# A change to a kernel

A Trainium2 kernel in raw Bass. Each change is traced through the code before it is run; then its result is given, and at the end why.

## The inputs

From the reference program:

~~~python
D_MODEL = 1024
BATCH = 1
SEQ = 2048
DEPTH = 1
PLE_DIM = 256
HEAD_DIM = 64
N_ATTN_HEADS = 8
ATTN_WIDTH = N_ATTN_HEADS * HEAD_DIM
DILATED_BRANCHES = ((128, 1), (512, 4), (2048, 16))
ATTN_BLOCK = 128
N_REL_BUCKETS = 32
REL_MAX_DISTANCE = 2048
SGU_GROUPS = 4
SGU_GROUP_WIDTH = 64
SGU_WIDTH = SGU_GROUPS * SGU_GROUP_WIDTH
SGU_CHUNK = 128
SSM_GROUP_CH = 16
SSM_WIDTH = 256
SSM_GROUPS = SSM_WIDTH // SSM_GROUP_CH
SSM_STATE = 64
MIX_WIDTH = ATTN_WIDTH + SGU_WIDTH + SSM_WIDTH
IN_WIDTH = 3 * ATTN_WIDTH + 2 * SGU_WIDTH + SSM_WIDTH
D_FF = 2816
FFN_CONV = 3
EPS = 1e-6
NEG_INF = -1e30
kernel_name = "hybrid_dilated_sgu_s5_block"
~~~

The reference program's inputs, by name, type and shape:

~~~text
x: float32 [1, 2048, 1024]
p: float32 [1, 1, 2048, 256]
rel_bias: float32 [32, 8]
norm_attn_g: float32 [1, 1024]
w_in: float32 [1, 1024, 2304]
sgu_ln_g: float32 [1, 256]
sgu_ln_b: float32 [1, 256]
sgu_w: float32 [1, 4, 128, 128]
sgu_b: float32 [1, 4, 128]
ssm_a_re: float32 [1, 16, 64]
ssm_a_im: float32 [1, 16, 64]
ssm_log_dt: float32 [1, 16]
ssm_b_re: float32 [1, 16, 64, 16]
ssm_b_im: float32 [1, 16, 64, 16]
ssm_c_re: float32 [1, 16, 16, 64]
ssm_c_im: float32 [1, 16, 16, 64]
ssm_d: float32 [1, 256]
ssm_glu_w: float32 [1, 256, 256]
ssm_glu_b: float32 [1, 256]
branch_norm_g: float32 [1, 1024]
w_out: float32 [1, 1024, 1024]
norm_ffn_g: float32 [1, 1024]
ffn_w_up: float32 [1, 1024, 5632]
ffn_conv_w: float32 [1, 3, 5632]
ffn_conv_b: float32 [1, 5632]
ffn_w_down: float32 [1, 2816, 1024]
norm_ple_g: float32 [1, 1024]
ple_w_gate: float32 [1, 1024, 1024]
ple_w_proj: float32 [1, 256, 1024]
final_norm_g: float32 [1024]
~~~

## The kernel

This version passes the check below. Parts that the changes do not touch are left out, as marked.

~~~python
from contextlib import ExitStack
import numpy as np
import concourse.bass as bass
from concourse import mybir
F32 = mybir.dt.float32
F32R = mybir.dt.float32r
I32 = mybir.dt.int32
ALU = mybir.AluOpType
ACT = mybir.ActivationFunctionType
AX = mybir.AxisListType
P = 128
EPS = 1e-6
DMA = 16
BANK = 512
# ... lines 15 to 19 left out
class RowsAhead:
    def __init__(self, nc, keep, tiles):
        self.mean_sq = keep.sb("ahead_mean_sq", [P, tiles])
        self.loaded, self.mean_ready = keep.sems("ahead_loaded", tiles), keep.sem("ahead_mean_ready")
        self.h1_stored, self.h1_last_stored = keep.sems("h1_stored", 2), keep.sem("h1_last_stored")
        self.tiles, self.rows = tiles, None
# ... lines 26 to 34 stand in the diff
        return ((q[0:HEAD, toks], qk_hi[pair][rows, toks]), (q[HEAD:P, toks], qk_lo[pair][rows, toks]),
                (k_hi[0:HEAD, toks], qk_hi[pairs + pair][rows, toks]), (k_hi[HEAD:P, toks], qk_hi[pairs + pair][rows, toks]),
                (k_lo[0:HEAD, toks], qk_lo[pairs + pair][rows, toks]), (k_lo[HEAD:P, toks], qk_lo[pairs + pair][rows, toks]))
class MixAhead:
    def __init__(self, nc, st, at, groups, gw, KC, pieces):
        self.at, taken = at, at
        def tile(name, shape):
            nonlocal taken
            t = st.over(f"ahead_{name}", [P] + shape, F32, taken)
# ... lines 44 to 48 left out
        self.part = tile("part", [pieces, PAIR])
# ... lines 50 to 52 left out
        self.z_loaded = st.sems("z_loaded_ahead", 2)
        self.groups = groups
class FinishAhead:
    def __init__(self, nc, keep, KC, D, W, row, p_row, gain):
        self.at = at = -(-nc.sbuf_base // LINE) * LINE
# ... lines 58 to 61 left out
        self.row = keep.over("row_ahead", [P, W], F32, at + 18 * piece)
        self.held, self.embed_at, self.D = 20 * piece, at + 12 * piece, D
        self.row_src, self.p_src, self.gain = row, p_row, gain
        self.g_in_loaded, self.w_hi_ready, self.w_lo_ready = (keep.sem(n) for n in ("g_in_loaded", "gate_hi_ready", "gate_lo_ready"))
        self.row_loaded, self.h2_stored, self.h2_last_stored = (keep.sem(n) for n in ("row_loaded", "h2_stored", "h2_last_stored"))
class Stage:
# ... lines 68 to 76 left out
    def sb(self, name, shape, dt=F32, align=32):
        return self.stack.enter_context(self.nc.sbuf_tensor(f"{self.name}_{name}", shape, dt, align_bytes=LINE if dt == F32R else align))
    def over(self, name, shape, dt, offset):
        return self.nc.alloc_sbuf_tensor_at(f"{self.name}_{name}", shape, dt, offset=offset)
    def banks(self, n=8):
        return [self.stack.enter_context(self.nc.psum_tensor(f"{self.name}_bank{i}", [P, BANK], F32)) for i in range(n)]
    def sem(self, name):
        self.semaphores.append(self.nc.alloc_semaphore(name=f"{self.name}_{name}"))
        return self.semaphores[-1]
    def sems(self, name, n):
        return [self.sem(f"{name}{i}") for i in range(n)]
# ... lines 88 to 90 left out
def chunk_loads(stage, name, tile, w):
    loaded = stage.sems(f"{name}_loaded", w.shape[0] // P)
    return [(tile[:, k, 0:w.shape[1]], w[k * P:(k + 1) * P, :], loaded[k]) for k in range(w.shape[0] // P)]
def normalise_and_transpose(nc, name, src, gain, hi, lo, ident, tokens, loads_ahead=()):
# ... lines 95 to 99 left out
    with Stage(nc, name) as st:
# ... lines 101 to 107 left out
        tile_loaded = st.sems("tile_loaded", GROUPS * TILES)
# ... lines 109 to 130 left out
        def _(pool):
            pool.dma_start(g[:, :], gain.rearrange("(k p) -> p k", p=P), allow_slow_non_contiguous=True).then_inc(gain_loaded, DMA)
            pool.wait_ge(tile_loaded[GROUPS * TILES - 1], DMA)
            for part, src, loaded in loads_ahead:
                pool.dma_start(part, src).then_inc(loaded, DMA)
# ... lines 136 to 202 left out
BRANCHES = ((128, 1), (512, 4), (2048, 16))
HEAD = 64
ROW = HEAD + 2
PAIR = 2 * ROW
LEAST, SUM = (0, PAIR - 1), (1, PAIR - 2)
PAIR_VALUES = slice(2, PAIR - 2)
BUCKETS = 32
BAND = 384
def bucket_table():
    table = np.zeros((BUCKETS + 1, len(BRANCHES), BAND), np.float32)
    half = BUCKETS // 2
# ... lines 214 to 228 left out
def column_of(branch, block):
    dil = BRANCHES[branch][1]
    chunk, residue = divmod(block, dil)
    return residue * (BRANCHES[2][0] // dil) + chunk * P
def attention(nc, qk_hi, qk_lo, v, bands, bands_stored, partial, stored, head_ahead, u_channels, u_ahead, u_loaded, ident):
    T = qk_hi.shape[2]
    PAIRS = qk_hi.shape[0] // 2
    NB = len(BRANCHES)
    BL = T // P
    HEADS = 2 * PAIRS
    units = attention_units()
    UH = len(units)
    branch_end = [max(n for n, u in enumerate(units) if u[0] == b) + 1 for b in range(NB)]
    branch_start = [0] + branch_end[:-1]
    blocks_to = [0]
    for _ in range(HEADS):
        for u in units:
            blocks_to.append(blocks_to[-1] + u[2])
    U = HEADS * UH
# ... lines 248 to 270 stand in the diff
        vals_loaded = st.sems("vals_loaded", NB)
        scored, maxed, exp_ready = st.sem("scored"), st.sem("maxed"), st.sem("exp_ready")
        turned, turned_copied = st.sem("turned"), st.sem("turned_copied")
        summed, summed_copied = st.sem("summed"), st.sem("summed_copied")
        part = st.sb("part", [P, NB, BL, PAIR])
        assert nc.sbuf_base - NB * BL * PAIR * 4 >= PART_AT, (nc.sbuf_base, NB * BL * PAIR * 4)
        assert nc.sbuf_base <= SSM_AT, nc.sbuf_base
        block = st.block()
# ... lines 279 to 284 stand in the diff
            return (j * (NB - 1) + b) * PARTS - BESIDE
        def by_distance(b, n, j):
            dil = BRANCHES[b][1]
            return spread[b - 1][n].rearrange("p (r c) -> p r c", r=dil), near[j % 2][n].rearrange("p (c r) -> p r c", r=dil)
        @block.sync
        def _(sp):
            def load_head(j):
                if j >= 2:
                    sp.wait_ge(scored, (j - 2) * UH + branch_end[0])
                    sp.wait_ge(spread_ready, spread_through(j - 2, NB - 1))
# ... lines 295 to 320 stand in the diff
                if pair:
                    sp.wait_ge(summed, pair_done(pair - 1, b))
                cols = slice(pair * P, (pair + 1) * P)
                dst = vals[:, b, :, PAIR_VALUES]
                if b == 0:
                    sp.dma_start(dst, v[:, cols].rearrange("(n p) d -> p n d", p=P)).then_inc(vals_loaded[b], DMA)
                elif b == 1:
                    for c in range(4):
                        sp.dma_start(dst[:, 4 * c:4 * c + 4], v[c * BANK:(c + 1) * BANK, cols].rearrange("(p r) d -> p r d", r=4)).then_inc(vals_loaded[b], DMA)
                else:
                    sp.dma_start(dst, v[:, cols].rearrange("(p r) d -> p r d", r=BL)).then_inc(vals_loaded[b], DMA)
            def store(pair, b):
                sp.wait_ge(summed_copied, pair_done(pair, b))
                cols = slice(pair * PAIR, (pair + 1) * PAIR)
                src = part[:, b]
                if b == 0:
                    sp.dma_start(partial[0, :, cols].rearrange("(n p) d -> p n d", p=P), src).then_inc(stored[b], DMA)
                elif b == 1:
                    for c in range(4):
                        sp.dma_start(partial[1, c * BANK:(c + 1) * BANK, cols].rearrange("(p r) d -> p r d", r=4),
# ... lines 341 to 352 stand in the diff
                pair, h = divmod(j, 2)
                for b in range(NB):
                    if h == 1:
                        store(pair, b)
                        if pair + 1 < PAIRS:
                            load_vals(pair + 1, b)
                    if b == 0:
# ... lines 360 to 362 left out
                            load_u()
                        if h == 0 and pair + 1 < PAIRS:
                            load_bias(pair + 1)
        @block.gpsimd
        def _(pool):
# ... lines 368 to 376 stand in the diff
                    for n in (1, 2, 0):
                        if j or b > 1 or n == 0:
                            nc.gpsimd.tensor_copy(*by_distance(b, n, j)).then_inc(spread_ready, 1)
        @block.tensor
        def _(pe):
# ... lines 382 to 398 stand in the diff
                for m in range(count):
                    at = m * (2 * P if prev else P)
                    blk = first + m
                    blocks = 1 if prev or at + 2 * P > BANK else 2
                    width = 2 * P if prev else blocks * P
# ... lines 404 to 412 left out
                    pe.matmul(out, queries, keys(k_hi), start=True, stop=False)
                    mm = pe.matmul(out, queries, keys(k_lo), start=False, stop=True)
                mm.then_inc(scored, 1)
            def turn(n):
                j, b, first, count, prev = place(n)
# ... lines 418 to 423 left out
            def weigh(n):
                j, b, first, count, prev = place(n)
# ... lines 426 to 433 left out
                back = BRANCHES[b][1]
                for m in range(count):
                    out = sum_bank[n % 2][:, m * ROW:(m + 1) * ROW]
                    parts = [(2 * m, first + m - back), (2 * m + 1, first + m)] if prev else [(m, first + m)]
                    for at, (piece, blk) in enumerate(parts):
                        mm = pe.matmul(out, expsT[:, n % 2, piece * P:(piece + 1) * P],
                                       vals[:, b, blk, h * ROW:(h + 1) * ROW], start=(at == 0), stop=(at == len(parts) - 1))
                mm.then_inc(summed, 1)
            for n in range(U + RING + 1):
                if n < U:
                    score(n)
                if 0 <= n - RING < U:
                    turn(n - RING)
                if 0 <= n - RING - 1 < U:
                    weigh(n - RING - 1)
        @block.vector
        def _(dve):
            def bias_and_max(n):
                j, b, first, count, prev = place(n)
# ... lines 453 to 463 stand in the diff
                if n >= RING:
                    dve.wait_ge(exp_ready, blocks_to[n - RING + 1])
                for m in range(count):
                    nc.vector.tensor_tensor_reduce(
                        scores[:, n % RING, m * width:(m + 1) * width], score_bank[n % 3][:, m * width:(m + 1) * width],
                        bias[pair % 2][:, h, b, 2 * P - width:2 * P], -0.125, 3e38, ALU.add, ALU.min,
                        part[:, b, first + m, LEAST[h]:LEAST[h] + 1]).then_inc(maxed, 1)
            def copy_turned(n):
                j, b, first, count, prev = place(n)
                width = count * (2 * P if prev else P)
                dve.wait_ge(turned, n + 1)
                if n >= 2:
                    dve.wait_ge(summed, n - 1)
# ... lines 477 to 484 stand in the diff
                if 0 <= n - RING < U:
                    copy_turned(n - RING)
        @block.scalar
        def _(act):
            def exponential(n):
                j, b, first, count, prev = place(n)
# ... lines 491 to 495 left out
                for m in range(count):
                    nc.scalar.activation(exps[:, n % RING, m * width:(m + 1) * width], scores[:, n % RING, m * width:(m + 1) * width],
                                         ACT.Exp, bias=part[:, b, first + m, LEAST[h]:LEAST[h] + 1], scale=-1.0).then_inc(exp_ready, 1)
            def copy_summed(n):
                j, b, first, count, prev = place(n)
                h = j % 2
                act.wait_ge(summed, n + 1)
                nc.scalar.copy(part[:, b, first:first + count, 1 + h * ROW - h:ROW + h * ROW - h],
# ... lines 504 to 511 stand in the diff
                if 0 <= n - RING - 1 < U:
                    copy_summed(n - RING - 1)
class Chain:
    def __init__(self, engine, done, per_step=0, i=0, n=0):
        self.engine, self.done, self.base, self.n = engine, done, i * per_step, n
# ... lines 517 to 519 left out
    def __call__(self, instruction):
        instruction.then_inc(self.done, 1)
        self.n += 1
        self.engine.wait_ge(self.done, self.base + self.n)
STATE = 64
CH = 16
L = 8
# ... lines 527 to 545 left out
        Q, at = self.Q, SSM_AT
# ... lines 547 to 554 left out
        self.B, self.C = (home.rearrange("p (a q c) -> p a q c", a=2, q=Q) for home in (b_home, c_home))
# ... lines 556 to 655 left out
        V, Q, M, C, B, Ba, Ca, powers, b_factor, ct, step = (
            self.nc.vector, self.Q, self.M, self.C, self.B, self.Ba, self.Ca, self.powers, self.b_factor, self.ct, self.step)
# ... lines 658 to 705 left out
def project_in(nc, x, gain, w_in, qk_hi, qk_lo, z, u_channels, rel_bias, bias_table, bias_lines, bands, bands_stored, parameters, head_ahead, ident):
    T, D = x.shape
    KC = D // P
    TILES = BANK // P
    G = T // BANK
    QK = qk_hi.shape[0] * P
    WIDE = 2 * P
    NH, NB = rel_bias.shape[1], len(BRANCHES)
# ... lines 714 to 717 left out
    NBLK = len(columns)
    units_to = [0]
# ... lines 720 to 722 left out
    U = units_to[-1]
# ... lines 724 to 726 left out
    with Stage(nc, "in") as st:
# ... lines 728 to 731 left out
        RING = 4
# ... lines 733 to 735 left out
        mean_sq, rms, rstd = (st.sb(n, [P, G, TILES]) for n in ("mean_sq", "rms", "rstd"))
        g_cols = st.sb("gain", [P, KC])
        w_raw = [st.sb(f"w{s}", [P, KC, WIDE]) for s in range(2)]
        result = st.sb("result", [P, RING, BANK])
        lookup = st.sb("lookup", [BUCKETS + 1, NB, BAND])
        spare = st.over("spare", [P, NB * BAND], F32, nc.sbuf_base - NB * BAND * 4)
        per_head = st.sb("per_head", [BUCKETS + 1, NH])
        bias_rows = st.sb("bias_rows", [NH, NB, BAND])
        bank = st.banks()
        product_bank, turn_bank, spare_bank = bank[0:RING], bank[RING:RING + 2], bank[RING + 2:]
        x_loaded = st.sems("x_loaded", TILES)
        gain_loaded = st.sem("gain_loaded")
        w_loaded = st.sems("w_loaded", 2)
        w_hi_ready, w_lo_ready = st.sem("w_hi_ready"), st.sem("w_lo_ready")
        mean_ready, eps_added, rms_ready, rstd_ready, rows_scaled = (
            st.sem(n) for n in ("mean_ready", "eps_added", "rms_ready", "rstd_ready", "rows_scaled"))
# ... lines 752 to 758 stand in the diff
        parameters.allocate(st, spare_bank[0], rows.rearrange("p t d -> p (t d)"), squares[:, 0, 0:2 * P], spare[:, 0:2 * P])
        assert nc.sbuf_base <= SSM_AT, nc.sbuf_base
        bias_bank = [spare_bank[0], spare_bank[1], product_bank[RING - 1]]
        def blocks():
            for g in range(G):
                for b in range(NBLK):
                    yield g, b, g * NBLK + b
        def units_of(B):
            return range(units_to[B], units_to[B + 1])
        is_qk = [columns[B % NBLK] < QK for B in range(G * NBLK) for _ in units_of(B)]
        is_u = [columns[B % NBLK] == U_COLS for B in range(G * NBLK) for _ in units_of(B)]
        qk_to = [0]
        for u in range(U):
            qk_to.append(qk_to[-1] + is_qk[u])
        def stores_through(u):
            return sum(2 if is_qk[v] else 1 for v in range(u % RING, u + 1, RING)) * DMA
        @block.sync
        def _(sp):
# ... lines 777 to 779 left out
            def load_w(B):
                first = columns[B % NBLK]
                sp.dma_start(w_raw[B % 2][:, :, :], w_chunks[:, :, first:first + WIDE]).then_inc(w_loaded[B % 2], DMA)
            def spread_bands(h):
                sp.dma_start(bands[h].rearrange("b (r j) -> b r j", j=BAND),
                             bias_lines[h].unsqueeze(1).to_broadcast([NB, P, BAND])).then_inc(bands_stored, DMA)
            def store(u, first, g, n):
                r = u % RING
                if is_qk[u]:
                    chunk, toks = first // P + n, slice(g * BANK, (g + 1) * BANK)
                    sp.wait_ge(result_hi_ready, qk_to[u] + 1)
                    sp.dma_start(qk_hi[chunk][:, toks], result_hi[:, r, :].bitcast(F32)).then_inc(stored[r], DMA)
                    sp.wait_ge(result_lo_ready, qk_to[u] + 1)
                    sp.dma_start(qk_lo[chunk][:, toks], result_lo[:, r, :].bitcast(F32)).then_inc(stored[r], DMA)
                elif is_u[u]:
                    sp.wait_ge(copied, u + 1)
                    sp.dma_start(u_channels[n * P:(n + 1) * P, :, g * (BANK // L):(g + 1) * (BANK // L)],
                                 result[:, r, :].rearrange("p (l m) -> p l m", l=L)).then_inc(stored[r], DMA)
                else:
# ... lines 799 to 810 stand in the diff
            sp.dma_start(lookup[:, :, :], bias_table).then_inc(bias_loaded, DMA)
            sp.wait_ge(ones_set, 1)
            sp.dma_start(per_head[0:BUCKETS, :], rel_bias).then_inc(bias_loaded, DMA)
            load_w(1)
            parameters.load(sp)
            sp.wait_ge(bias_copied, NB)
            sp.dma_start(bias_lines, bias_rows[:, :, :]).then_inc(lines_stored, DMA)
            for g, b, B in blocks():
                if B + 2 < G * NBLK:
                    sp.wait_ge(w_lo_ready, B + 1)
                    load_w(B + 2)
                if b == 0 and g + 1 < G:
                    sp.wait_ge(transposed, (g + 1) * KC)
                    load_x(g + 1)
                if B == (G - 1) * NBLK:
                    sp.wait_ge(mean_ready, G * TILES)
                    parameters.load_b(sp)
                if B == 1:
                    sp.wait_ge(lines_stored, DMA)
                if 1 <= B <= NH:
                    spread_bands(B - 1)
# ... lines 832 to 840 stand in the diff
                n = g * TILES + t
                act.wait_ge(x_loaded[t], (g + 1) * DMA)
                if n >= 2:
                    act.wait_ge(mean_ready, n - 1)
                nc.scalar.activation(squares[:, n % 2], rows[:, t], ACT.Square, scale=D ** -0.5,
# ... lines 846 to 852 left out
            def split_w(B):
                act.wait_ge(w_loaded[B % 2], (B // 2 + 1) * DMA)
                if B >= 2:
                    act.wait_ge(product_ready, units_to[B - 1])
                nc.scalar.copy(w_hi[B % 2][:, :, :], w_raw[B % 2][:, :, :]).then_inc(w_hi_ready, 1)
            def evict(u):
                r = u % RING
                width = BANK if is_qk[u] else WIDE
                if u >= RING:
                    act.wait_ge(stored[r], stores_through(u - RING))
# ... lines 863 to 893 left out
        def _(dve):
# ... lines 895 to 911 left out
            for b in range(NB):
                dve.wait_ge(looked_up, b + 1)
                nc.vector.tensor_copy(bias_rows[:, b, :], bias_bank[b][0:NH, 0:BAND]).then_inc(bias_copied, 1)
# ... lines 915 to 924 left out
        def _(pe):
# ... lines 926 to 952 left out
            pe.wait_ge(bias_loaded, 2 * DMA)
            for b in range(NB):
                pe.matmul(bias_bank[b][0:NH, 0:BAND], per_head[:, :], lookup[:, b, :], start=True, stop=True).then_inc(looked_up, 1)
            pe.wait_ge(lo_written, KC)
            pe.wait_ge(bias_copied, NB)
# ... lines 958 to 986 left out
def state_space(nc, U, u_loaded, p, parameters, mix, ident, loads_ahead, part_stored, part_stores, mix_ahead, mix_ahead_loads):
    _, G, M = U.shape
    T, W = M * L, G * CH
# ... lines 990 to 992 left out
    with Stage(nc, "ssm") as st:
# ... lines 994 to 1011 left out
        stored = mix_ahead.ssm_stored
# ... lines 1013 to 1024 left out
        def _(sp):
# ... lines 1026 to 1032 left out
            for part, src, loaded in loads_ahead:
                sp.dma_start(part, src).then_inc(loaded, DMA)
            for stored_part, count in zip(part_stored, part_stores):
                sp.wait_ge(stored_part, count)
            for tile, src, loaded in mix_ahead_loads:
                sp.dma_start(tile, src, allow_slow_non_contiguous=True).then_inc(loaded, DMA)
            for h in range(HM):
                for l in range(0, L, 4):
                    sp.wait_ge(out_ready, h * L + l + 4)
                    sp.dma_start(mix_view[:, h, l:l + 4], Y[:, h, l:l + 4]).then_inc(stored, DMA)
        @block.gpsimd
        def _(pool):
# ... lines 1045 to 1052 left out
            nc.gpsimd.tensor_tensor(d_diag[:, :, :], ident[0:CH, 0:CH].unsqueeze(1).to_broadcast([CH, G, CH]),
                                    d_cols[:, :].unsqueeze(2).to_broadcast([CH, G, CH]), ALU.mult).then_inc(d_spread, 1)
# ... lines 1055 to 1124 left out
        def _(act):
# ... lines 1126 to 1128 left out
            for q in range(Q):
                if q == 2:
                    act.wait_ge(k_done, 1)
                    for e in range(2):
                        for half in range(2):
                            nc.scalar.copy(kernel_rows.rearrange("c (q e) k -> c e q k", e=2)[:, e, 4 * half:4 * half + 4, :],
                                           bank[4 + 2 * e + half][0:CH, :].rearrange("c (q k) -> c q k", q=4)).then_inc(k_copied, 1)
# ... lines 1136 to 1185 left out
def mix_and_project(nc, partial, z, sgu, ssm_out, x, gain, w_raw, w_loads, h, rows_ahead, ahead, ident):
    NB, T, _ = partial.shape
# ... lines 1188 to 1191 left out
    AW = D - SW - GW
# ... lines 1193 to 1197 left out
    RING = 4
# ... lines 1199 to 1202 left out
    with Stage(nc, "mixed") as st:
# ... lines 1204 to 1238 left out
        loaded, stored = st.sems("loaded", RING), rows_ahead.h1_stored
# ... lines 1240 to 1253 left out
        def _(sp):
# ... lines 1255 to 1257 left out
            def load_part(i, j):
                at = bass.ds(i * RING + j, 1)
                sp.dma_start(part[j].rearrange("p (b g) d -> p b (g d)", b=NB), part_tiles[at].rearrange("a p b d -> (a p) b d")).then_inc(loaded[j], DMA)
            def load_rest(i, j):
                at = bass.ds(i * RING + j, 1)
                sp.dma_start(rows[j][:, AW + GW:D], ssm_tiles[at].rearrange("a p d -> (a p) d")).then_inc(loaded[j], DMA)
                sp.dma_start(resid[j][:, :], x_tiles[at].rearrange("a p d -> (a p) d")).then_inc(loaded[j], DMA)
# ... lines 1265 to 1276 left out
            sp.wait_ge(ahead.ssm_stored, T // P // 4 * DMA)
# ... lines 1278 to 1289 left out
            for t in range(rows_ahead.tiles):
                sp.wait_ge(stored[t % 2], (t // 2 + 1) * DMA)
                sp.dma_start(rows_ahead.rows[:, t], h_tiles[t]).then_inc(rows_ahead.loaded[t], DMA)
# ... lines 1293 to 1296 left out
        def _(act):
            def square_ahead(t):
                act.wait_ge(rows_ahead.loaded[t], DMA)
# ... lines 1300 to 1383 left out
        def _(dve):
# ... lines 1385 to 1389 left out
            def drops(i, j):
# ... lines 1391 to 1393 left out
                else:
                    dve.wait_ge(loaded[j % RING], i * (N_LOADS * DMA) + ((j // RING + 1) * N_LOADS - (j % RING == 0)) * DMA)
# ... lines 1396 to 1453 left out
            def add_resid(i, j, half):
                cols = slice(half * BANK, (half + 1) * BANK)
                if half == 0:
                    dve.wait_ge(stored[j % 2], i * (RING // 2 * DMA) + j // 2 * DMA)
                dve.wait_ge(product_ready, i * (RING * HALVES) + (j * HALVES + half + 1))
# ... lines 1459 to 1499 left out
            dve.wait_ge(loaded[0], (N_LOADS - 1) * DMA)
# ... lines 1501 to 1569 left out
        def _(pool):
# ... lines 1571 to 1583 left out
            def step(i, last, opening):
                for j in range(RING):
# ... lines 1586 to 1591 left out
                    pool.dma_start(h_tiles[bass.ds(i * RING + j, 1)].rearrange("a p d -> (a p) d"), result[j % 2][:, :]).then_inc(stored[j % 2], DMA)
# ... lines 1593 to 1596 left out
def feed_forward(nc, h1, gain, w_up, conv_w, conv_b, w_down, h2, act_rows, down_sums, w_gate_loads, shared, shared_at, rows_ahead, g_in, ahead, ident):
    T, D = h1.shape
# ... lines 1599 to 1603 left out
    PART = T // HALVES
    TG = PART // BANK
    TILES = BANK // P
    NH = D // BANK
# ... lines 1608 to 1616 left out
    RING = 4
# ... lines 1618 to 1634 left out
    VALUE, GATE = 0, 1
# ... lines 1636 to 1641 left out
    at = [{product: j for j, product in enumerate(o)} for o in order]
# ... lines 1643 to 1650 left out
    with Stage(nc, "ffn") as st:
# ... lines 1652 to 1693 left out
        rows_loaded = [st.sems(f"rows_loaded{g}_", TILES) for g in range(2)]
# ... lines 1695 to 1698 left out
        w_loaded = st.sems("w_loaded", 2)
# ... lines 1700 to 1705 left out
        act_stored = st.sems("act_stored", RING)
        a_loaded = st.sems("a_loaded", RAW)
        a_hi_ready, a_lo_ready, a_done, gathered, added = (st.sem(n) for n in ("a_hi_ready", "a_lo_ready", "a_done", "gathered", "added"))
        resid_loaded, stored = st.sems("resid_loaded", 2), ahead.h2_stored
# ... lines 1710 to 1729 left out
        def wait_raw(engine, W):
            engine.wait_ge(w_loaded[W % 2], loads_through(W))
        def wait_feature_done(engine, n, f):
            if f == FH - 1:
                engine.wait_ge(gathered, (n + 1) * TILES)
            else:
                engine.wait_ge(a_done, n * (FH - 1) + f + 1)
        def wait_slot_free(engine, h, j):
            if j >= SLOTS:
                engine.wait_ge(product_done, h * N + j - SLOTS + 1)
            elif h and j < 4:
                wait_feature_done(engine, h * PASSES - 1, unit_features[-2][-1])
            elif h:
                wait_feature_done(engine, h * PASSES - 1, FH - 1)
        def wait_region_free(engine, h, u):
            if u < 2:
                engine.wait_ge(product_done, (h + 1) * N - (2 if u == 0 else 0))
            else:
                p, j = divmod(u - 2, PER_PASS)
                wait_feature_done(engine, h * PASSES + p, unit_features[j][-1])
# ... lines 1750 to 1769 left out
        def _(sp):
# ... lines 1771 to 1805 left out
            def load_resid(h, p):
# ... lines 1807 to 1814 left out
                else:
                    sp.wait_ge(stored, (h * STORES + (1 if p == 2 else 2)) * DMA)
# ... lines 1817 to 1829 left out
            for h in range(HALVES):
# ... lines 1831 to 1835 left out
                for p in range(PASSES):
# ... lines 1837 to 1839 left out
                    for j, fs in enumerate(unit_features):
# ... lines 1841 to 1845 left out
                        if h + 1 < HALVES and p == 0 and j == 0:
                            sp.wait_ge(act_ready, (h + 1) * F * TG)
                            for h1_stored in rows_ahead.h1_stored:
                                sp.wait_ge(h1_stored, (T // P // 2 - 1) * DMA)
# ... lines 1850 to 1854 left out
                        if h + 1 == HALVES and 0 <= n < KC:
                            part, src, loaded = w_gate_loads[n]
                            if n == 0:
                                sp.wait_ge(product_done, HALVES * N)
                            sp.dma_start(part, src).then_inc(loaded, DMA)
                    if h + 1 == HALVES and p == PASSES - 1:
                        sp.wait_ge(stored, STORES * DMA)
# ... lines 1862 to 1865 left out
        def _(act):
            def split_gate(k):
                part, _, loaded = w_gate_loads[k]
                act.wait_ge(loaded, DMA)
                act.wait_ge(ahead.g_in_loaded, DMA)
                if k == 6:
                    act.wait_ge(stored, (HALVES * STORES - 1) * DMA)
# ... lines 1873 to 1900 left out
            def split_sums(h, n):
# ... lines 1902 to 1905 left out
                if h and kind == 4:
                    act.wait_ge(stored, (h * STORES - 1) * DMA)
# ... lines 1908 to 1920 left out
            def split_unit(h, u):
                if u == DOWN_UNITS:
                    return
                W = h * UNITS + F + u
# ... lines 1925 to 1939 left out
            def keep(h, f, kind):
                n_f = h * F + f
                X, Y, Z = up_banks(f)
                dst, src, kept = {1: (raw[f % 2][:, VALUE, 2:2 + BANK], X, p1_kept), 5: (raw[f % 2][:, GATE, 2 + BANK:2 + PART], Z, p5_kept),
# ... lines 1944 to 1951 left out
                nc.scalar.copy(dst, src[:, :]).then_inc(kept, 1)
            def start_conv(h, f, c):
# ... lines 1954 to 1965 left out
                nc.scalar.activation(conv[:, n, tg], src, ACT.Identity, scale=taps[:, 2, col:col + 1], bias=taps[:, 3, col:col + 1]).then_inc(conv_started, 1)
# ... lines 1967 to 2042 left out
        def _(dve):
# ... lines 2044 to 2092 left out
            def sum_weights(h, f, which):
                W = h * UNITS + f
# ... lines 2095 to 2119 left out
            def split_unit(h, u):
                if u == DOWN_UNITS:
                    return
                W = h * UNITS + F + u
# ... lines 2124 to 2132 left out
            def add(h, f, kind):
                n_f = h * F + f
                X, Y, Z = up_banks(f)
                n, tg, src, kept, ready = {2: (VALUE, 0, Y, p1_kept, value0_ready), 3: (VALUE, 1, Z, u2_kept, value1_ready),
                                           7: (GATE, 1, X, p5_kept, gate1_ready)}[kind]
                dst = raw[f % 2][:, n, 2 + tg * BANK:2 + (tg + 1) * BANK]
                dve.wait_ge(product_done, h * N + at[h][f, kind] + 1)
                dve.wait_ge(kept, n_f + 1)
                nc.vector.tensor_tensor(dst, src[:, :], dst, ALU.add).then_inc(ready, 1)
# ... lines 2142 to 2159 left out
            def multiply(h, f, tg):
# ... lines 2161 to 2166 left out
                if h and f == 0:
                    dve.wait_ge(stored, h * STORES * DMA)
# ... lines 2169 to 2281 left out
        def _(pe):
# ... lines 2283 to 2301 left out
            def multiply(h, j):
                f, kind = order[h][j]
                n_f = h * F + f
                X, Y, Z = up_banks(f)
# ... lines 2306 to 2350 left out
            def down(h, p):
                fresh = p in (0, 1, 3, 5)
                for j, fs in enumerate(unit_features):
# ... lines 2354 to 2356 left out
                    for i, f in enumerate(fs):
# ... lines 2358 to 2360 left out
                        for t in range(TILES):
# ... lines 2362 to 2364 left out
                            toks = slice(t * P, (t + 1) * P)
# ... lines 2366 to 2393 left out
        def _(pool):
# ... lines 2395 to 2420 left out
            def load_pieces(n):
                i, half = divmod(n, 2)
# ... lines 2423 to 2429 left out
            def sum_pieces(n):
                i, half = divmod(n, 2)
# ... lines 2432 to 2459 left out
            def store(h, n):
# ... lines 2461 to 2463 left out
                if h or n:
                    pool.wait_ge(stored, (h * STORES + n) * DMA)
                pool.dma_start(h2[first:first + BANK, col * BANK:(col + 1) * BANK].rearrange("(t p) n -> p t n", p=P),
                               resid[h][b][:, :, :]).then_inc(stored, DMA)
# ... lines 2468 to 2490 left out
            pool.wait_ge(stored, (HALVES * STORES - 1) * DMA)
def embed_and_finish(nc, h, p, ahead, w_embed, final_gain, out, ident):
    T, D = h.shape
    KC, PC = D // P, p.shape[1] // P
    W = D + PC * P
    RING = 4
# ... lines 2497 to 2502 left out
    with Stage(nc, "finish") as st:
# ... lines 2504 to 2523 left out
        rows_loaded, stored = [ahead.row_loaded] + st.sems("rows_loaded", RING - 1), st.sems("stored", 2)
# ... lines 2525 to 2539 left out
        def _(sp):
# ... lines 2541 to 2543 left out
            for part, src, loaded in w_embed_loads:
                sp.dma_start(part, src).then_inc(loaded, DMA)
# ... lines 2546 to 2555 left out
            sp.dma_start(out_tiles[T // P - 1], result[LAST % 2][:, :]).then_inc(last_stored, DMA)
            for s in range(2):
                sp.wait_ge(stored[s], (steps * RING // 2 - s) * DMA)
            sp.wait_ge(last_stored, DMA)
        @block.scalar
        def _(act):
# ... lines 2562 to 2602 left out
            for k, (part, _, loaded) in enumerate(w_embed_loads):
                act.wait_ge(loaded, DMA)
# ... lines 2605 to 2607 left out
        def _(dve):
# ... lines 2609 to 2626 left out
            def add_gated(i, j, half):
# ... lines 2628 to 2630 left out
                nc.vector.tensor_tensor(gate[:, half, :], gate[:, half, :], embed_bank[half][:, :], ALU.mult).then_inc(multiplied, 1)
# ... lines 2632 to 2699 left out
def hybrid_block(nc, x, p, rel_bias, bias_table, w, out):
    T, D = x.shape
    KC = D // P
    AW = 512
# ... lines 2704 to 2707 left out
    qk_hi = scratch("hi_qk_transposed", [2 * AW // P, P, T])
    qk_lo = scratch("lo_qk_transposed", [2 * AW // P, P, T])
# ... lines 2710 to 2712 left out
    bands = scratch("bias_bands", [AW // HEAD, len(BRANCHES), P * BAND])
# ... lines 2714 to 2718 left out
    with Stage(nc, "whole") as whole:
        ident = whole.sb("ident", [P, P])
        bands_stored = whole.sem("bands_stored")
# ... lines 2722 to 2725 left out
        head_ahead = HeadAhead(nc, whole, T)
# ... lines 2727 to 2777 left out
~~~

## The check

Each version is built for the chip and then run in the instruction-level simulator with its race detector on. The run must end, and the outputs must be finite and agree with the reference within bounds. A version can fail by a data race, a semaphore race, a deadlock, NaN or inf, wrong values, a read of memory that it has not written, or a refusal by the build. The simulator fills memory that was never written with NaN and refuses most reads of bytes that still belong to an earlier tile.

## Change 1, to the kernel above

~~~diff
--- before.py
+++ after.py
@@ -26,9 +26,14 @@
 class HeadAhead:
     def __init__(self, nc, keep, T):
         self.at = at = -(-nc.sbuf_base // LINE) * LINE
-        self.tokens = T // 2
+        self.halves = [slice(0, T // 2), slice(T // 2, T)]
+        self.bias = keep.over("bias0", [P, 2, len(BRANCHES), 2 * P], F32, at + T * 4)
+        self.bias_loaded, self.stored = keep.sem("bias0_loaded"), keep.sems("results_stored", 4)
         self.near = [keep.over(f"near0_{name}", [P, T], F32R, at + n * T * 4) for name, n in (("q", 4), ("k_hi", 5), ("k_lo", 0))]
         self.loaded = keep.sem("near0_loaded")
+    def bands(self, bands, tile, pair):
+        return [(tile[:, h, b, :], bands[pair * 2 + h, b, 127:127 + (BAND - 1) * P].rearrange("(q j) -> q j", j=BAND - 1)[:, 0:2 * P])
+                for h in range(2) for b in range(len(BRANCHES))]
     def loads(self, qk_hi, qk_lo, near, toks, j):
         pair, rows, pairs = j // 2, slice(j % 2 * HEAD, (j % 2 + 1) * HEAD), qk_hi.shape[0] // 2
         q, k_hi, k_lo = (t.bitcast(F32) for t in near)
@@ -248,23 +253,22 @@
     PARTS = 3
     BESIDE = 2
     SPREAD_AT = 4
-    HALF = head_ahead.tokens
     with Stage(nc, "att") as st:
         st.sb("held_k_lo", [P, T], F32R)
-        near = [head_ahead.near, [st.sb(f"{name}1", [P, T], F32R) for name in ("q", "k_hi", "k_lo")]]
-        st.sb("held_q_k_hi", [P, 2 * T], F32R)
-        assert nc.sbuf_base == head_ahead.at + 6 * T * 4
-        spread = [[st.sb(f"{name}_by{BRANCHES[b][1]}", [P, T], F32R) for name in ("q", "k_hi", "k_lo")] for b in range(1, NB)]
-        vals = st.sb("v", [P, NB, BL, PAIR])
-        bias = [st.sb(f"bias{s}", [P, 2, NB, 2 * P]) for s in range(2)]
+        st.sb("held_bias0", [P, 2, NB, 2 * P])
+        bias = [head_ahead.bias, st.sb("bias1", [P, 2, NB, 2 * P])]
         RING = 3
         scores = st.sb("scores", [P, RING, BANK])
         exps = st.sb("exps", [P, RING, BANK])
+        assert nc.sbuf_base == head_ahead.at + 4 * T * 4, (nc.sbuf_base, head_ahead.at)
+        st.sb("held_q_k_hi", [P, 2 * T], F32R)
+        near = [head_ahead.near, [st.sb(f"{name}1", [P, T], F32R) for name in ("q", "k_hi", "k_lo")]]
+        spread = [[st.sb(f"{name}_by{BRANCHES[b][1]}", [P, T], F32R) for name in ("q", "k_hi", "k_lo")] for b in range(1, NB)]
+        vals = st.sb("v", [P, NB, BL, PAIR])
         expsT = st.sb("expsT", [P, 2, BANK])
         bank = st.banks()
         score_bank, turn_bank, sum_bank = bank[0:3], bank[3:6], bank[6:8]
         head_loaded = st.sems("head_loaded", 2)
-        first_loaded, first_bias = head_ahead.loaded, st.sem("first_bias")
         spread_ready, ones_set = st.sem("spread_ready"), st.sem("ones_set")
         spread_by_dve, spread_by_act = st.sem("spread_by_dve"), st.sem("spread_by_act")
         bias_loaded = st.sems("bias_loaded", 2)
@@ -279,6 +283,11 @@
         def place(n):
             j, i = divmod(n, UH)
             return (j,) + units[i]
+        def wait_head(engine, j):
+            if j:
+                engine.wait_ge(head_loaded[j % 2], (j // 2 + j % 2) * 6 * DMA)
+            else:
+                engine.wait_ge(head_ahead.loaded, 2 * 6 * DMA)
         def operands(j, b):
             return near[j % 2] if b == 0 else spread[b - 1]
         def spread_through(j, b):
@@ -295,26 +304,18 @@
                 if j == 2:
                     sp.wait_ge(spread_by_dve, 1)
                     sp.wait_ge(spread_by_act, 1)
-                load_tokens(j, slice(0, T), head_loaded[j % 2])
+                for dst, src in head_ahead.loads(qk_hi, qk_lo, near[j % 2], slice(0, T), j):
+                    sp.dma_start(dst, src).then_inc(head_loaded[j % 2], DMA)
             def load_u():
                 sp.wait_ge(scored, (HEADS - 2) * UH + branch_end[0])
                 sp.wait_ge(spread_ready, spread_through(HEADS - 2, NB - 1))
                 for l in range(L):
                     sp.dma_start(u_ahead[l * CH:(l + 1) * CH, :, :], u_channels[:, l, :].rearrange("(g c) m -> c g m", c=CH)).then_inc(u_loaded, DMA)
-            def load_tokens(j, toks, loaded):
-                for dst, src in head_ahead.loads(qk_hi, qk_lo, near[j % 2], toks, j):
-                    sp.dma_start(dst, src).then_inc(loaded, DMA)
-            def load_band(pair, h, b, loaded):
-                sp.dma_start(bias[pair % 2][:, h, b, :],
-                             bands[pair * 2 + h, b, 127:127 + (BAND - 1) * P].rearrange("(q j) -> q j", j=BAND - 1)[:, 0:2 * P]
-                             ).then_inc(loaded, DMA)
             def load_bias(pair):
                 if pair >= 2:
                     sp.wait_ge(maxed, blocks_to[(pair - 1) * 2 * UH])
-                for h in range(2):
-                    for b in range(NB):
-                        if pair or h or b:
-                            load_band(pair, h, b, bias_loaded[pair % 2])
+                for dst, src in head_ahead.bands(bands, bias[pair % 2], pair):
+                    sp.dma_start(dst, src).then_inc(bias_loaded[pair % 2], DMA)
             def pair_done(pair, b):
                 return (2 * pair + 1) * UH + branch_end[b]
             def load_vals(pair, b):
@@ -341,12 +342,9 @@
                                      src[:, 4 * c:4 * c + 4]).then_inc(stored[b], DMA)
                 else:
                     sp.dma_start(partial[2, :, cols].rearrange("(p r) d -> p r d", r=BL), src).then_inc(stored[b], DMA)
-            sp.wait_ge(bands_stored, PAIRS * 2 * DMA)
-            load_band(0, 0, 0, first_bias)
-            load_tokens(0, slice(HALF, T), head_loaded[0])
-            load_vals(0, 0)
-            load_bias(0)
-            for b in range(1, NB):
+            for results_stored, count in zip(head_ahead.stored, head_ahead.stored_counts):
+                sp.wait_ge(results_stored, count)
+            for b in range(NB):
                 load_vals(0, b)
             load_head(1)
             for j in range(HEADS):
@@ -368,9 +366,8 @@
             flat = vals.rearrange("p b n d -> p (b n) d")
             nc.gpsimd.memset(flat[:, :, 0:2], 1.0).then_inc(ones_set, 1)
             nc.gpsimd.memset(flat[:, :, PAIR - 2:PAIR], 1.0).then_inc(ones_set, 1)
-            pool.wait_ge(first_loaded, 6 * DMA)
             for j in range(HEADS):
-                pool.wait_ge(head_loaded[j % 2], (j // 2 + 1) * 6 * DMA)
+                wait_head(pool, j)
                 for b in range(1, NB):
                     if j:
                         pool.wait_ge(scored, (j - 1) * UH + branch_end[b])
@@ -382,17 +379,13 @@
             def score(n):
                 j, b, first, count, prev = place(n)
                 if n % UH == branch_start[b]:
-                    if n == 0:
-                        pe.wait_ge(first_loaded, 6 * DMA)
-                    elif b == 0:
-                        pe.wait_ge(head_loaded[j % 2], (j // 2 + 1) * 6 * DMA)
+                    if b == 0:
+                        wait_head(pe, j)
                     else:
                         pe.wait_ge(spread_ready, spread_through(j, b))
                     if j == 0 and b == 1:
                         pe.wait_ge(spread_by_dve, 1)
                         pe.wait_ge(spread_by_act, 1)
-                if j == 0 and b == 0 and first <= HALF // P < first + count:
-                    pe.wait_ge(head_loaded[0], 6 * DMA)
                 if n >= 3:
                     pe.wait_ge(maxed, blocks_to[n - 2])
                 q, k_hi, k_lo = operands(j, b)
@@ -453,11 +446,11 @@
                 pair, h = divmod(j, 2)
                 width = 2 * P if prev else P
                 if n == 0:
-                    dve.wait_ge(first_bias, DMA)
-                elif h == 0 and n == branch_start[1]:
-                    dve.wait_ge(bias_loaded[0], (2 * NB - 1) * DMA)
+                    dve.wait_ge(head_ahead.bias_loaded, 2 * NB * DMA)
+                    for results_stored, through in zip(head_ahead.stored, head_ahead.stored_counts):
+                        dve.wait_ge(results_stored, through)
                 elif h == 0 and n % UH == 0:
-                    dve.wait_ge(bias_loaded[pair % 2], ((pair // 2 + 1) * 2 * NB - (pair + 1) % 2) * DMA)
+                    dve.wait_ge(bias_loaded[pair % 2], (pair // 2 + pair % 2) * 2 * NB * DMA)
                 if h == 0 and pair and n % UH == branch_start[b]:
                     dve.wait_ge(stored[b], pair * N_VALS[b] * DMA)
                 dve.wait_ge(scored, n + 1)
@@ -477,8 +470,7 @@
                 nc.vector.tensor_copy(expsT[:, n % 2, 0:width], turn_bank[n % 3][:, 0:width]).then_inc(turned_copied, 1)
             for n in range(U + RING):
                 if n == SPREAD_AT:
-                    dve.wait_ge(first_loaded, 6 * DMA)
-                    dve.wait_ge(head_loaded[0], 6 * DMA)
+                    wait_head(dve, 0)
                     nc.vector.tensor_copy(*by_distance(1, 1, 0)).then_inc(spread_by_dve, 1)
                 if n < U:
                     bias_and_max(n)
@@ -504,8 +496,7 @@
                                sum_bank[n % 2][:, 0:count * ROW].rearrange("p (n d) -> p n d", d=ROW)[:, :, 1 - h:ROW - h]).then_inc(summed_copied, 1)
             for n in range(U + RING + 1):
                 if n == SPREAD_AT:
-                    act.wait_ge(first_loaded, 6 * DMA)
-                    act.wait_ge(head_loaded[0], 6 * DMA)
+                    wait_head(act, 0)
                     nc.scalar.copy(*by_distance(1, 2, 0)).then_inc(spread_by_act, 1)
                 if n < U:
                     exponential(n)
@@ -752,7 +743,7 @@
         transposed, hi_written, lo_written = st.sem("transposed"), st.sem("hi_written"), st.sem("lo_written")
         product_ready, copied = st.sem("product_ready"), st.sem("copied")
         result_hi_ready, result_lo_ready = st.sem("result_hi_ready"), st.sem("result_lo_ready")
-        stored = st.sems("stored", RING)
+        stored = head_ahead.stored
         bias_loaded, ones_set, looked_up, bias_copied, lines_stored = (
             st.sem(n) for n in ("bias_loaded", "ones_set", "looked_up", "bias_copied", "lines_stored"))
         block = st.block()
@@ -799,12 +790,15 @@
                     sp.wait_ge(copied, u + 1)
                     sp.dma_start(z[g * BANK + n * P:g * BANK + (n + 1) * P, first - QK:first - QK + WIDE],
                                  result[:, r, 0:WIDE]).then_inc(stored[r], DMA)
-            def load_first_head():
+            def load_bands():
                 sp.wait_ge(product_ready, units_to[(G - 1) * NBLK])
-                last = units_to[head_ahead.tokens // BANK * NBLK] - 1
+                sp.wait_ge(bands_stored, NH * DMA)
+                for dst, src in head_ahead.bands(bands, head_ahead.bias, 0):
+                    sp.dma_start(dst, src).then_inc(head_ahead.bias_loaded, DMA)
+            def load_first_head(half, last):
                 for u in range(last - RING + 1, last + 1):
                     sp.wait_ge(stored[u % RING], stores_through(u))
-                for dst, src in head_ahead.loads(qk_hi, qk_lo, head_ahead.near, slice(0, head_ahead.tokens), 0):
+                for dst, src in head_ahead.loads(qk_hi, qk_lo, head_ahead.near, head_ahead.halves[half], 0):
                     sp.dma_start(dst, src).then_inc(head_ahead.loaded, DMA)
             load_x(0)
             load_w(0)
@@ -832,9 +826,11 @@
                 for n, u in enumerate(units_of(B)):
                     store(u, columns[b], g, n)
                 if B == (G - 1) * NBLK + 1:
-                    load_first_head()
-            for u in range(U - RING, U):
-                sp.wait_ge(stored[u % RING], stores_through(u))
+                    load_bands()
+                    load_first_head(0, units_to[G // 2 * NBLK] - 1)
+                if B == (G - 1) * NBLK + QK // WIDE + 1:
+                    load_first_head(1, units_to[(G - 1) * NBLK + QK // WIDE + 1] - 1)
+            head_ahead.stored_counts = [stores_through(u) for u in range(U - RING, U)]
         @block.scalar
         def _(act):
             def square(g, t):
~~~

### Trace

1. The diff, hunk by hunk.
 - `HeadAhead`: `tokens` becomes `halves`. New tile `bias` [P,2,3,256] at `at + T*4`. New semaphores `bias0_loaded` and `results_stored` x4. New helper `bands`.
 - `attention` allocation: bias0, bias1, scores and exps move to the front; near1, spread and vals move up. `first_bias` is removed.
 - New `wait_head`. `load_tokens` and `load_band` are folded in. `load_bias` now serves pairs from 1 on.
 - SP prologue: the `bands_stored` wait and the loads for head 0 and bias 0 are gone; four waits on `head_ahead.stored` are added.
 - Pool, PE, DVE and ACT: the head waits change, and DVE at `n == 0` waits on `bias_loaded` and the four store counts.
 - `project_in`: `stored = head_ahead.stored`. `load_bands` and a two-half `load_first_head` are added. The final store waits are dropped and `stored_counts` is recorded.

2. Layout of attention, relative to `at`, in bytes per partition.
 - held_k_lo 0 to 8192. held_bias0 is 2*3*256*4 = 6144, so 8192 to 14336. bias1 to 20480, scores (3*512*4) to 26624, exps to 32768.
 - The assert wants `4*T*4` = 32768, which matches. `head_ahead.bias` at `at + T*4` = 8192 coincides with its held range.
 - held_q_k_hi 32768 to 49152 matches near0 n = 4, 5. near1 ends at 73728, spread at 122880, vals (3*16*132*4 = 25344) at 148224, expsT at 152320, part at 177664.
 - Before the change the sum was 49152+49152+25344+12288+12288+4096+25344 = 177664. It is unchanged, so the `PART_AT` and `SSM_AT` asserts see the same base.

3. Is bias0 in `project_in` loaded over live data? The allocations at lines 728 to 731 are left out. near0 already lands at 0 to 8192 and 32768 to 49152 under `product_ready >= units_to[(G-1)*NBLK]`. That fits two-slot transposed tiles of 8*512*4 = 16384 bytes per slot, slot 0 free once group 2 is multiplied and group 3 in slot 1. Bias0 at 8192 to 14336 is in the same 16 KiB slot as k_lo, and `load_bands` begins with that same wait. The printed lines agree with this; the tile itself is not shown.

4. Are the bands written before they are read? `spread_bands(B - 1)` is issued for B = 1 to 8, giving 8*16 = 128. `load_bands` at B = 28 waits `NH * DMA` = 128. Later band reads are issued by SP too, after that wait. The slice 127 to 127+383*128 = 49151 stays inside 49152. Six loads give 96, and DVE waits `2 * NB * DMA` = 96.

5. Unit counts. The width 2304 over 256 gives 9 blocks. Per group there are 4 QK blocks of 2 units, one u block of 2, and 4 others of 4, so 26. U = 104, and 104 % 4 = 0. `range(U - RING, U)` therefore maps to r = 0, 1, 2, 3, the order in which `zip` pairs them.

6. First half: `units_to[18] - 1` = 51. Units 48 to 51 cover every residue, and `stores_through` is cumulative, so groups 0 and 1 (tokens 0 to 1023) are stored. Could a later store's increments meet this wait early? `evict(u)` waits `stores_through(u - RING)` before its slot is rewritten, and the store of u follows that copy. Increments of u+4 thus cannot precede completion of u.

7. Second half: at B = 27+5 = 32, last = `units_to[32] - 1`, the end of block index 4 in group 3. Are all QK blocks in indices 0 to 4? `columns` is left out. The `+ 1` fits four QK blocks plus one leading u block, and QK first also works. The stores awaited have been issued by SP in blocks up to 32, so there is no self-wait. Both halves give 12 DMAs, 192, which is `2 * 6 * DMA` in `wait_head`.

8. Removing the final store waits leaves up to four stores in flight as the stage ends. They read `result` if the last block is v or z, which have four units each. Earlier result_hi and result_lo stores are closed because ACT waited for them when reusing each ring slot. Where is `result`? With 65536 for transposed tiles, 32768 for weights, 16384 for hi/lo results, 16384 rows and 8192 squares (sizes partly inferred), it starts near 139264+224+16384 = 155872 and ends at 164064.

9. Who in attention writes 155872 to 164064? Only `part` (152320 to 177664). Its first writer is the DVE reduction with output `part[:, b, first + m, LEAST...]`, and DVE at `n == 0` has already waited for all four `stored_counts`. ACT writes part in `copy_summed` only after `summed`, which depends on exponentials and so on `maxed`. That closes through DVE.

10. Do unguarded early writers touch it? The Pool memsets of ones go to vals, 122880 to 148224, with no store wait. That is over rows, squares and the raw weights, below `result` by 7.6 KB. Pool, ACT and DVE spread copies go to 73728 to 122880, over weights, result_hi/lo and rows; they also follow `head_ahead.loaded`. SP's loads of vals, near1 and bias1 follow SP's own four waits.

11. DRAM ordering: v, z and u_channels stores once ended before the stage did. Now SP in attention waits all four counts before `load_vals`, `load_head(1)` and `load_u`; each DMA's full 16 means landed data, as the Trainium skill's DMA page says. z is read only in later stages.

12. Counts afterwards. `head_loaded`: j = 1 wants 6 DMAs, j = 2 wants (1+0)*6 with its semaphore first used then, j = 3 wants 12, j = 7 wants (3+1)*6 = 24. `bias_loaded`: pair 1 wants 6, pair 2 wants 6, pair 3 wants 12. All match the loads made. `load_bias(2)` waits for pair 0's `maxed`, protecting bias0.

13. Lifetimes: `results_stored` and `bias0_loaded` belong to `whole`, so ending stage "in" does not release them. `stored_counts` is set while building `project_in`, before attention uses it. Five more semaphores live through later stages; the full total cannot be formed, but the growth is small. The removed names `first_bias`, `first_loaded` and `HALF` have no printed use left.

14. Weighing: no printed line fails. The riskiest access is the DVE write into `part` over `result` while stores may still read it, closed by `dve.wait_ge(results_stored, through)`. What remains open is the left-out column order and tile sizes. The forecast is a pass.

Verdict before the run: it passes the check (chance of passing: 83 in 100).

### Result

The version passed the check. It also gave the right result on a Trainium2 chip.

## Why change 1 passed

A near version failed with a data race:

~~~text
RaceCondition: Single-core race (core 0)
WRITE(att_part) without proper synchronization with prior op READ(in_result) that updates whole_results_stored0 to 544, but this WRITE only waited on whole_results_stored0 >= 528. The prior op is SDMA packets on HWDGE queue of SP (qSPDynamicHW) engines 0,1,2,3,4,5,6,7,8,9,10,11,12,13,14,15 (#224 on engine 0).
Prior Instruction I-503 :  SP DMACopy wait:S[in_copied]>=101 out=[dt.float32@z_rows_set+1573632:[[1024, 128], [1, 256]]] in=[dt.float32@in_result_set:[[2048, 128], [1, 256]]] queue=qSPDynamicHW mode=Copy oob_is_err=True cce_op=AluOpType.bypass single_packet=False ant_dge_precooked=True  update:S[whole_results_stored0]+=16
[cut]
~~~

From that version to this one:

~~~diff
--- before.py
+++ after.py
@@ -448,4 +448,6 @@
                 if n == 0:
                     dve.wait_ge(head_ahead.bias_loaded, 2 * NB * DMA)
+                    for results_stored, through in zip(head_ahead.stored, head_ahead.stored_counts):
+                        dve.wait_ge(results_stored, through)
                 elif h == 0 and n % UH == 0:
                     dve.wait_ge(bias_loaded[pair % 2], (pair // 2 + pair % 2) * 2 * NB * DMA)
~~~

The deciding overlap is `part` in attention against `result` in `project_in`. The SP's output DMAs still read `result` when the first stage ends, because that stage no longer waits for its last stores. The DVE is the first writer of `part`, through `part[:, b, first + m, LEAST[h]:LEAST[h] + 1]`. The SP's own wait on the four counts holds back only what the SP issues. Nothing before unit 0 on the DVE passes through it: head 0 and bias 0 were loaded earlier.

The two added lines make the DVE itself wait for every final count. ACT's writes in `copy_summed` come behind `summed`, which needs those reductions.

The near version lacks exactly these lines, and its message names this pair: WRITE(att_part) against READ(in_result). The read waits `in_copied` >= 101, so it is unit 100, slot 0. Slot 0 serves 26 units, 8 of them with two stores: 34 stores, 544. The DVE was covered only to 528, one store short; likely that came through `evict`'s wait before slot 0 was reused. The rule is the message's: a write over a DMA's source is synchronized with that DMA's read once it is ordered behind the DMA's full count. The DMA page likewise says that only the full increment means the DMA has finished.

The trace in hindsight. The forecast was right. Steps 8 and 9 decided it: stores reading `result` outlive the stage, only `part` overlaps it, and the DVE waits for the four counts. The near version's message confirms that pair. Recounted: 26 units per group, 104 in all, `part` from 152320 to 177664, 98304 + 16384 + 16384 + 8192 = 139264, and head counts of 6, 6, 12 and 24 loads. Steps 3, 7 and 8 rested partly on left-out tiles and column order. The message shows that the overlap is real and that a 256-column `z` store is unit 100; the pass settles the doubts about column order and space for this build.

To carry over. When a stage's closing store waits are moved into the next stage, list each engine that first writes over the stores' source buffer and check that it waits, itself or through a chain, for the final count. A wait on the DMA-issuing queue covers only what is ordered behind that queue.
